# A change to a kernel

A Trainium2 kernel in raw Bass. Each change is traced through the code before it is run; then its result is given, and at the end why.

## The inputs

From the reference program:

~~~python
D_MODEL = 1024
BATCH = 1
SEQ = 256
DEPTH = 1
DEC_BATCH = 8
DEC_SEQ = 8
PAST_LEN = 2048
PAGE_SIZE = 128
D_MIX = D_MODEL
CONV_W = D_MIX // 2
CONV_GROUPS = 8
CONV_K = 3
LRU_W = D_MIX - CONV_W
LRU_HEADS = 8
LRU_HEAD_DIM = LRU_W // LRU_HEADS
LRU_CONV_K = 4
LRU_C = 8.0
N_EXPERTS = 32
TOP_K = 4
D_FF = D_MODEL
SWIGLU_LIMIT = 7.0
SWIGLU_ALPHA = 1.702
MOE_BLOCK = 128
LN_EPS = 1e-5
RMS_EPS = 1e-6
DEEPNORM_ALPHA = (2.0 * DEPTH) ** 0.25
DEEPNORM_BETA = (8.0 * DEPTH) ** -0.25
IN_COLS = 3 * CONV_W + 2 * LRU_W
kernel_name = "hybrid_conv_rglru_moe_decoder_step"
~~~

The reference program's inputs, by name, type and shape:

~~~text
x_prompt: float32 [1, 256, 1024]
x_sample: float32 [8, 8, 1024]
state_conv_a: float32 [1, 8, 2, 512]
state_conv_b: float32 [1, 8, 3, 512]
state_lru_h: float32 [1, 8, 512]
w_in: float32 [1, 1024, 2560]
conv_a_w: float32 [1, 3, 512]
conv_b_w: float32 [1, 4, 512]
conv_b_b: float32 [1, 512]
lru_wa: float32 [1, 8, 64, 64]
lru_ba: float32 [1, 512]
lru_wi: float32 [1, 8, 64, 64]
lru_bi: float32 [1, 512]
lru_lambda: float32 [1, 512]
gn_a: float32 [1, 512]
gn_b: float32 [1, 512]
w_out: float32 [1, 1024, 1024]
ln1_g: float32 [1, 1024]
ln1_b: float32 [1, 1024]
router_w: float32 [1, 1024, 32]
router_b: float32 [1, 32]
exp_w_gate: float32 [1, 32, 1024, 1024]
exp_b_gate: float32 [1, 32, 1024]
exp_w_up: float32 [1, 32, 1024, 1024]
exp_b_up: float32 [1, 32, 1024]
exp_w_down: float32 [1, 32, 1024, 1024]
exp_b_down: float32 [1, 32, 1024]
ln2_g: float32 [1, 1024]
ln2_b: float32 [1, 1024]
~~~

## The kernel

This version passes the check below. Parts that the changes do not touch are left out, as marked.

~~~python
import math
from contextlib import ExitStack
import concourse.bass as bass
from concourse import mybir
P = 128
D = 1024
CH = D // P
SEQ = 256
NB, DS = 8, 8
T = SEQ + NB * DS
TILES = [(0, 128), (128, 128), (256, 64)]
CW = 512
CT = CW // P
HIST = 3
SEG = HIST + DS
S0 = HIST + SEQ
FW = S0 + NB * SEG
OW = FW - HIST
NE, TOPK = 32, 4
UT = 64
MAXU = NE + T * TOPK // UT
TABW = MAXU + 2
HALF = D // 2
SLOTW = 4 * D
NSLOT = 6
ALPHA = 2.0 ** 0.25
LIMIT, SWISH = 7.0, 1.702
LN_EPS, RMS_EPS = 1e-5, 1e-6
LRU_C = 8.0
GELU_A, GELU_B = 0.044715, math.sqrt(2.0 / math.pi)
ROW_WA, ROW_WB, ROW_CB, ROW_BA, ROW_BI, ROW_LAM, ROW_GA, ROW_GB = 0, 3, 7, 8, 9, 10, 11, 12
ROW_SA, ROW_SB, ROW_H0, ROWS = 13, 29, 53, 61
OUT_PA, OUT_PB, OUT_PH, OUT_SA, OUT_SB, OUT_SH, OUTS = 0, 2, 5, 6, 22, 46, 54
IN_GROUPS = [(3, 3), (4, 4), (2, 5), (0, 3), (1, 4)]
LRU_BANKS = [(4, 5), (6, 1), (0, 0)]
CONV_BANKS = [(2, 3), (4, 5), (0, 0)]
LOGIT_BANKS = [1, 7, 3]
SUM_BANKS = [(5, 6), (7, 4), (1, 1)]
SUM_ORDER = (0, 2, 1)
PRIOR = [0, 0, 0, 3, 2, 2]
def hybrid_layer(nc, a):
    fp32, bf16 = mybir.dt.float32, mybir.dt.bfloat16
    i32, u32 = mybir.dt.int32, mybir.dt.uint32
    ALU, ACT, AX = mybir.AluOpType, mybir.ActivationFunctionType, mybir.AxisListType
    with ExitStack() as ctx:
        def sb(name, shape, dt=fp32):
            return ctx.enter_context(nc.sbuf_tensor(name, shape, dt))
        def sem(name):
            return ctx.enter_context(nc.semaphore(name))
        ring = sb("ring", [P, NSLOT, SLOTW])
        x = sb("x", [P, 3, D])
        xT = sb("xT", [P, CH, T])
        ident = sb("ident", [P, P])
        ones = sb("ones", [P, P])
        ones_bf = sb("ones_bf", [P, P], bf16)
        earlier_bf = sb("earlier_bf", [P, P], bf16)
        four_ident = sb("four_ident", [P, NE])
        half_sel = sb("half_sel", [2, P])
        part_sel = sb("part_sel", [66, P], bf16)
        bias_parts = sb("bias_parts", [66, 2, HALF], bf16)
        iota_i = sb("iota_i", [P, P], i32)
        iota_e = sb("iota_e", [P, NE])
        unit_base = sb("unit_base", [P, TABW])
        unit_steps = sb("unit_steps", [P, T // UT - 1])
        iota_s = sb("iota_s", [P, UT])
        part_1 = sb("part_1", [P, 1])
        router_w = sb("router_w", [P, CH, NE])
        router_b = sb("router_b", [P, NE])
        ln_g = sb("ln_g", [P, D])
        ln_b = sb("ln_b", [P, D])
        stats = sb("stats", [P, 3, 12])
        mean_var = sb("mean_var", [P, 3, 2])
        rstd = sb("rstd", [P, 3])
        shift = sb("shift", [P, 3])
        unit_expert = sb("unit_expert", [1, TABW], i32)
        units_through = sb("units_through", [1, NE], i32)
        last_unit = sb("last_unit", [1, 1], i32)
        AREA = 15600
        area = sb("area", [P, AREA])
        at = [0]
        def carve(parts, *dims, dt=fp32):
            n = math.prod(dims)
            v = area[0:parts, at[0]:at[0] + n]
            at[0] += n
            assert at[0] <= AREA, at[0]
            if dt != fp32:
                v = v.bitcast(dt)
            if len(dims) == 2:
                v = v.rearrange("p (a b) -> p a b", b=dims[1])
            elif len(dims) == 3:
                v = v.rearrange("p (a b c) -> p a b c", b=dims[1], c=dims[2])
            return v
# ... lines 93 to 97 left out
        mult = carve(P, CT, OW)
# ... lines 99 to 115 left out
        at[0] = 0
        total = carve(P, 3, D)
        logit_part = carve(P, 3, P)
        logits = carve(P, 3, NE)
# ... lines 120 to 139 left out
        xTu = carve(P, HALF)
# ... lines 141 to 148 left out
        bank = [ctx.enter_context(nc.psum_tensor(f"bank{i}", [P, 512], fp32)) for i in range(8)]
        S = {n: sem(n) for n in (
# ... lines 151 to 165 left out
        x_in, x1_ok, ln2_ok = ([sem(f"{n}{t}") for t in range(3)] for n in ("x_in", "x1_ok", "ln2_ok"))
# ... lines 167 to 173 left out
        def slot_src(s, e):
            m = experts[s // 2]
            rows = m[e, (s % 2) * HALF:(s % 2 + 1) * HALF, :] if isinstance(e, int) else \
                m[bass.ds(e, 1), (s % 2) * HALF:(s % 2 + 1) * HALF, :].rearrange("o k n -> (o k) n")
            return rows.rearrange("(c p) n -> p c n", p=P)
        def slot(s):
            return ring[:, s, :].rearrange("p (c n) -> p c n", n=D)
        def sample_cols(v_, j):
            w_ = v_[:, j, S0:OW]
            return bass.AP(tensor=w_.tensor, offset=w_.offset, ap=[w_.ap[0], (SEG, NB), (1, DS)])
        @block.sync
        def _(sp):
            for t, (t0, n) in enumerate(TILES):
                src = a["x_prompt"][0, t0:t0 + n, :] if t < 2 else a["x_sample"].rearrange("b s d -> (b s) d")
                sp.dma_start(x[0:n, t, :], src).then_inc(x_in[t], 16)
            for i, (g, s) in enumerate(IN_GROUPS[:3]):
                first_col = g * CW
                if i == 0:
                    first_col += 2 * P
                    sp.dma_start(ring[:, s, :].rearrange("p (c n) -> p c n", n=CW)[:, :, 0:2 * P],
                                 w_in_v[:, :, g * CW:first_col]).then_inc(S["first_cols"], 16)
                if i == 1:
                    sp.wait_ge(S["params_in"], 16 * 11)
                sp.dma_start(ring[:, s, :].rearrange("p (c n) -> p c n", n=CW)[:, :, first_col - g * CW:CW],
                             w_in_v[:, :, first_col:(g + 1) * CW]).then_inc(slot_loaded[s], 16)
            for s in range(3):
                sp.dma_start(slot(s), slot_src(s, 0)).then_inc(slot_loaded[s], 16)
            for i, (g, s) in enumerate(IN_GROUPS[3:]):
                sp.wait_ge(S["proj_done"], CT * (i + 1))
                sp.dma_start(ring[:, s, :].rearrange("p (c n) -> p c n", n=CW),
                             w_in_v[:, :, g * CW:(g + 1) * CW]).then_inc(slot_loaded[s], 16)
            sp.wait_ge(S["proj_done"], 3 * CT)
            sp.dma_start(slot(5), w_out_v[:, CT:CH, :]).then_inc(slot_loaded[5], 16)
            sp.wait_ge(S["proj_done"], 4 * CT)
            sp.dma_start(slot(3), w_out_v[:, 0:CT, :]).then_inc(slot_loaded[3], 16)
            for s, done, count in ((4, "proj_done", 5 * CT), (5, "lru_psum", 3), (3, "out_psum", 3)):
                sp.wait_ge(S[done], count)
                sp.dma_start(slot(s), slot_src(s, 0)).then_inc(slot_loaded[s], 16)
            for t in range(3):
                sp.wait_ge(x1_ok[t], 1)
            for v, name in ((ln_g, "ln2_g"), (ln_b, "ln2_b")):
                sp.dma_start(v[:, :], a[name].partition_broadcast(P).rearrange("p o n -> p (o n)"))\
                    .then_inc(S["ln2_in"], 16)
            sp.wait_ge(S["tab_ok"], 1)
            def expert_load(e, before):
                used = sp.value_load(units_through[0:1, before], min_val=1, max_val=MAXU)
                for s in range(NSLOT):
                    sp.wait_ge(half_used[s // 2] if s % 2 == 0 else S[product_done[s // 2]], used)
                    sp.dma_start(slot(s), slot_src(s, e)).then_inc(slot_loaded[s], 16)
            expert_load(1, slice(0, 1))
            with sp.Fori(2, NE) as e:
                expert_load(e, bass.ds(e - 1, 1))
            for t in (1, 0, 2):
                t0, n = TILES[t]
                sp.wait_ge(ln2_ok[t], 1)
                dst = a["y_prompt"][0, t0:t0 + n, :] if t < 2 else a["y_sample"].rearrange("b s d -> (b s) d")
                sp.dma_start(dst, total[0:n, t, :]).then_inc(S["out_dma"], 16)
            sp.wait_ge(S["out_dma"], 48)
            sp.wait_ge(S["states_dma"], 96)
        @block.gpsimd
        def _(pool):
            g = nc.gpsimd
            step = [0]
            def settle(ins):
                step[0] += 1
                ins.then_inc(S["pool_step"], 1)
                pool.wait_ge(S["pool_step"], step[0])
            settle(g.memset(ident[:, :], 0.0))
            g.affine_select(out=ident[:, :], in_=ident[:, :], compare_op=ALU.not_equal, fill=1.0, base=0,
                            pattern=[[-1, P]], channel_multiplier=1).then_inc(S["ident_ok"], 1)
            g.memset(ones[:, :], 1.0).then_inc(S["consts_ok"], 1)
            settle(g.memset(ones_bf[:, :], 1.0))
            g.affine_select(out=earlier_bf[:, :], in_=ones_bf[:, :], compare_op=ALU.is_gt, fill=0.0, base=0,
                            pattern=[[1, P]], channel_multiplier=-1).then_inc(S["consts_ok"], 1)
            pool.wait_ge(S["consts_ok"], 2)
            settle(g.affine_select(out=half_sel[:, :], in_=ones[0:2, :], compare_op=ALU.is_ge, fill=0.0,
                                   base=0, pattern=[[1, P]], channel_multiplier=-UT))
            g.affine_select(out=half_sel[:, :], in_=half_sel[:, :], compare_op=ALU.is_ge, fill=0.0,
                            base=UT - 1, pattern=[[-1, P]], channel_multiplier=UT).then_inc(S["consts_ok"], 1)
            settle(g.iota(iota_i[:, :], pattern=[[1, P]], base=0, channel_multiplier=0))
            g.tensor_copy(iota_e[:, :], iota_i[:, 0:NE]).then_inc(S["consts_ok"], 1)
            g.tensor_copy(iota_s[:, :], iota_i[:, 0:UT]).then_inc(S["consts_ok"], 1)
            g.tensor_scalar(unit_steps[:, :], iota_i[:, 1:T // UT], UT, None, ALU.mult).then_inc(S["consts_ok"], 1)
            g.memset(bias_parts[:, :, :], 0.0).then_inc(S["parts_zero"], 1)
            g.memset(part_sel[:, :], 0.0).then_inc(S["parts_zero"], 1)
            pool.wait_ge(S["parts_zero"], 2)
            pool.wait_ge(S["consts_ok"], 6)
            for i, p in enumerate((0, 32, 64)):
                g.tensor_copy(part_sel[p:p + 2, :], half_sel[:, :]).then_inc(S["sel_ok"], 1)
                pool.wait_ge(S["sel_ok"], i + 1)
            settle(g.iota(iota_i[:, 0:TABW], pattern=[[UT, TABW]], base=1, channel_multiplier=0))
            settle(g.tensor_copy(unit_base[:, :], iota_i[:, 0:TABW]))
            settle(g.iota(iota_i[:, 0:1], pattern=[[1, 1]], base=1, channel_multiplier=1))
            g.tensor_copy(part_1[:, :], iota_i[:, 0:1]).then_inc(S["consts_ok"], 1)
            pool.wait_ge(S["chan_ok"], 1)
            samples = slice(S0, FW)
            for j in range(CT):
                last = g.tensor_copy(
                    xl_pad[:, j, samples].rearrange("p (b s) -> p b s", s=SEG)[:, :, 0:3],
                    chan[:, j, ROW_SB:ROW_SB + 3 * NB].rearrange("p (b k) -> p b k", k=3))
                last = g.tensor_copy(
                    cv_pad[:, j, samples].rearrange("p (b s) -> p b s", s=SEG)[:, :, 1:3],
                    chan[:, j, ROW_SA:ROW_SA + 2 * NB].rearrange("p (b k) -> p b k", k=2))
                last.then_inc(S["hist_ok"], 1)
            def put(col, n, src):
                return g.tensor_copy(states[:, :, col:col + n], src)
            def put_samples(j, col, n, src, first_col):
                return g.tensor_copy(
                    states[:, j, col:col + n * NB].rearrange("p (b k) -> p b k", k=n),
                    src.rearrange("p (b s) -> p b s", s=SEG)[:, :, first_col:first_col + n])
# ... lines 284 to 290 left out
                g.tensor_copy(states[:, j, OUT_SH:OUT_SH + NB], xc[:, j, S0 + DS - 1:OW:SEG])
            pool.wait_ge(S["cv_ok"], 4 * 2)
            put(OUT_PA, 2, cv_pad[:, :, S0 - 2:S0])
            for j in range(CT):
                last = put_samples(j, OUT_SA, 2, cv_pad[:, j, samples], SEG - 2)
            last.then_inc(S["states_ok"], 1)
            pool.wait_ge(S["ln1_in"], 32)
            pool.wait_ge(S["norm_ok"], 1)
            settle(g.tensor_tensor(x[:, 0, :], x[:, 0, :], ln_g[:, :], ALU.mult))
            g.tensor_tensor(x[:, 0, :], x[:, 0, :], ln_b[:, :], ALU.add).then_inc(x1_ok[0], 1)
            def bias_load(e, m, s):
                src = biases[m][e, :].rearrange("(h n) -> h n", h=2) if isinstance(e, int) else \
                    biases[m][bass.ds(e, 1), :].rearrange("o (h n) -> (o h) n", h=2)
                pool.dma_start(bias_rows[0:2, m, :], src).then_inc(S[s], 16)
            pool.wait_ge(S["states_dma"], 96)
            def load_gu(e):
                bias_load(e, 0, "gu_bias_in")
                bias_load(e, 1, "gu_bias_in")
            def split(count):
                whole, rest = bias_rows[0:2, 0:2, :], bias_rows[32:34, 0:2, :]
                g.tensor_copy(bias_parts[0:2, :, :], whole).then_inc(S["high_ok"], 1)
                pool.wait_ge(S["parts_zero"], 2)
                pool.wait_ge(S["high_ok"], count)
                g.tensor_tensor(rest, whole, bias_parts[0:2, :, :], ALU.subtract).then_inc(S["rest_ok"], 1)
                pool.wait_ge(S["parts_zero"], 2)
                pool.wait_ge(S["rest_ok"], count)
                g.tensor_copy(bias_parts[32:34, :, :], rest).then_inc(S["mid_ok"], 1)
                pool.wait_ge(S["parts_zero"], 2)
                pool.wait_ge(S["mid_ok"], count)
                g.tensor_tensor(bias_parts[64:66, :, :], rest, bias_parts[32:34, :, :], ALU.subtract)\
                    .then_inc(S["gu_split"], 1)
            load_gu(0)
            bias_load(0, 2, "down_bias_in")
            pool.wait_ge(S["gu_bias_in"], 32)
            split(1)
            pool.wait_ge(S["tab_ok"], 1)
            n_unit = pool.value_load(units_through[0:1, NE - 1:NE], min_val=NE, max_val=MAXU)
            e = pool.value_load(unit_expert[0:1, 1:2], min_val=0, max_val=NE - 1)
            pool.wait_ge(S["gu_split"], 1)
            load_gu(e)
            with pool.Fori(0, n_unit) as u:
                e_down = pool.value_load(unit_expert[0:1, bass.ds(u + 1, 1)], min_val=0, max_val=NE - 1)
                e_gu = pool.value_load(unit_expert[0:1, bass.ds(u + 2, 1)], min_val=0, max_val=NE - 1)
                gu_in, used, splits = pool.to_reg(u * 32 + 64), pool.to_reg(u + 1), pool.to_reg(u + 2)
                pool.wait_ge(S["tab_ok"], 1)
                pool.wait_ge(S["gu_bias_in"], gu_in)
                pool.wait_ge(S["gu_bias_used"], used)
                split(splits)
                pool.wait_ge(S["tab_ok"], 1)
                pool.wait_ge(S["gu_split"], splits)
                load_gu(e_gu)
                pool.wait_ge(S["tab_ok"], 1)
                pool.wait_ge(S["down_bias_used"], used)
                bias_load(e_down, 2, "down_bias_in")
            pool.wait_ge(S["gu_bias_in"], n_unit * 32 + 64)
            pool.wait_ge(S["down_bias_in"], n_unit * 16 + 16)
            pool.wait_ge(S["ln2_in"], 32)
            pool.wait_ge(S["ln2_norm"], 1)
            settle(g.tensor_tensor(total[:, 0, :], total[:, 0, :], ln_g[:, :], ALU.mult))
            g.tensor_tensor(total[:, 0, :], total[:, 0, :], ln_b[:, :], ALU.add).then_inc(ln2_ok[0], 1)
        @block.scalar
        def _(act):
            s_ = nc.scalar
            step = [0]
            def settle(ins):
                step[0] += 1
                ins.then_inc(S["act_step"], 1)
                act.wait_ge(S["act_step"], step[0])
            for row, name, n in ((ROW_WA, "conv_a_w", 3), (ROW_WB, "conv_b_w", 4)):
                act.dma_start(params[row:row + n, :], a[name][0]).then_inc(S["params_in"], 16)
            for row, name in ((ROW_CB, "conv_b_b"), (ROW_BA, "lru_ba"), (ROW_BI, "lru_bi"), (ROW_LAM, "lru_lambda"),
                              (ROW_GA, "gn_a"), (ROW_GB, "gn_b")):
                act.dma_start(params[row:row + 1, :], a[name]).then_inc(S["params_in"], 16)
# ... lines 364 to 393 left out
            def gate_sigmoids(j):
                act.wait_ge(S["gates_psum"], j + 1)
                s_.activation(decay[:, j, :], bank[4][:, 0:OW], ACT.Sigmoid, bias=chan[:, j, ROW_BA:ROW_BA + 1])
                s_.activation(drive[:, j, :], bank[5][:, 0:OW], ACT.Sigmoid, bias=chan[:, j, ROW_BI:ROW_BI + 1])\
                    .then_inc(S["sig_ok"], 1)
# ... lines 399 to 412 left out
            act.wait_ge(S["xt_psum"], 3)
            for t, (t0, n) in enumerate(TILES):
                last = s_.mul(x[0:n, t, :], x[0:n, t, :], ALPHA)
            last.then_inc(S["x_scaled"], 1)
# ... lines 417 to 442 left out
            def x1t(t):
                act.wait_ge(S["x1t_psum"], t + 1)
                if t < 2:
                    for h_ in range(2):
                        last = s_.copy(xT[:, 4 * h_:4 * h_ + 4, t * P:(t + 1) * P],
                                       bank[((2, 3), (4, 5))[t][h_]][:, :].rearrange("p (c n) -> p c n", c=4))
                else:
                    last = s_.copy(xT[:, :, 2 * P:T], bank[0][:, :].rearrange("p (c n) -> p c n", c=CH))
                last.then_inc(S["x1t_act"], 1)
            def logit_parts(t):
                n = TILES[t][1]
                act.wait_ge(S["part_psum"], t + 1)
                s_.copy(logit_part[:, t, 0:n], bank[LOGIT_BANKS[t]][:, 0:n]).then_inc(S["part_ok"], 1)
# ... lines 456 to 473 left out
            for t, (t0, n) in enumerate(TILES):
                act.wait_ge(x1_ok[t], 1)
                s_.mul(total[0:n, t, :], x[0:n, t, :], ALPHA).then_inc(S["scaled_ok"], 1)
            act.wait_ge(S["gathered"], 1)
            s_.copy(x_rows, bank[3][:, :]).then_inc(S["rows_ok"], 1)
            act.wait_ge(S["xu_psum"], 1)
            s_.copy(xTu, bank[3][:, :]).then_inc(S["xu_ok"], 1)
            act.wait_ge(S["tab_ok"], 1)
            n_unit = act.value_load(units_through[0:1, NE - 1:NE], min_val=NE, max_val=MAXU)
            with act.Fori(0, n_unit) as u:
# ... lines 484 to 491 left out
                act.wait_ge(S["xu_psum"], u + 2)
                s_.copy(xTu, bank[3][:, :]).then_inc(S["xu_ok"], 1)
                act.wait_ge(S["y_done"], u + 1)
                s_.copy(y_rows, bank[2][:, :]).then_inc(S["y_ok"], 1)
            for t, (t0, n) in enumerate(TILES):
                act.wait_ge(S["ln2_var"], t + 1)
                s_.activation(rstd[0:n, t:t + 1], rstd[0:n, t:t + 1], ACT.Sqrt).then_inc(S["ln2_rstd"], 1)
                if t == 0:
                    act.wait_ge(S["shift_ok"], 2)
# ... lines 501 to 503 left out
        def _(dve):
            v = nc.vector
            step = [0]
            def settle(ins):
                step[0] += 1
                ins.then_inc(S["dve_step"], 1)
                dve.wait_ge(S["dve_step"], step[0])
# ... lines 511 to 535 left out
            dve.wait_ge(S["lam_exp"], 1)
            v.tensor_scalar(w, q, 1.0, None, ALU.add).then_inc(S["lam_w"], 1)
            dve.wait_ge(S["lam_w"], 1)
            settle(v.tensor_scalar(d, w, -1.0, None, ALU.add))
# ... lines 540 to 549 left out
            v.tensor_scalar(lam8[:, 0, :], res, -LRU_C, None, ALU.mult)
            v.tensor_scalar(lam8[:, 1, :], res, LRU_C, None, ALU.mult).then_inc(S["lam_ok"], 1)
            dve.wait_ge(S["hist_ok"], CT)
            dve.wait_ge(S["pads_ok"], 1)
# ... lines 554 to 571 left out
            def masked_v(j):
                dve.wait_ge(S["proj_done"], 3 * CT + j + 1)
                v.tensor_tensor(cv_pad[:, j, HIST:S0], bank[j][:, 0:SEQ], gate_c[:, j, 0:SEQ], ALU.mult)\
                    .then_inc(S["cv_ok"], 1)
                v.tensor_tensor(cv_pad[:, j, S0:FW].rearrange("p (b s) -> p b s", s=SEG)[:, :, HIST:SEG],
                                bank[j][:, SEQ:T].rearrange("p (b s) -> p b s", s=DS),
                                gate_c[:, j, SEQ:T].rearrange("p (b s) -> p b s", s=DS), ALU.mult)\
                    .then_inc(S["cv_ok"], 1)
            dve.wait_ge(S["ath_ok"], CT)
            settle(v.tensor_tensor(tmp, decay, decay, ALU.mult))
            v.scalar_tensor_tensor(mult, tmp, 1.0, mult, ALU.add, ALU.mult).then_inc(S["one_m"], 1)
            settle(v.tensor_tensor(drive, drive, xc, ALU.mult))
            dve.wait_ge(S["c_ok"], CT)
# ... lines 585 to 593 left out
            v.tensor_tensor_scan(h, decay.rearrange("p c w -> p (c w)"), drive.rearrange("p c w -> p (c w)"),
                                 0.0, ALU.mult, ALU.add).then_inc(S["h_ok"], 1)
            masked_v(1)
            dve.wait_ge(S["h_ok"], 1)
# ... lines 598 to 607 left out
            def conv_a_tile(j):
                dve.wait_ge(S["cv_ok"], 2 * (j + 1))
                settle(v.tensor_scalar(conv_a[:, j, :], cv_pad[:, j, 1:1 + OW], chan[:, j, ROW_WA:ROW_WA + 1],
                                       None, ALU.mult))
                for k in range(1, 3):
                    last = v.scalar_tensor_tensor(conv_a[:, j, :], cv_pad[:, j, 1 + k:1 + k + OW],
                                                  chan[:, j, ROW_WA + k:ROW_WA + k + 1], conv_a[:, j, :],
                                                  ALU.mult, ALU.add)
                    if k == 1:
                        settle(last)
                last.then_inc(S["conv_ok"], 1)
            def gated_a(j):
                dve.wait_ge(S["proj_done"], 4 * CT + j + 1)
                dve.wait_ge(S["gained_ok"], j + 1)
                for dst, conv, s in ((mixT[:, j, :], conv_gained, "bank_dve"), (plain_a[:, j, 0:T], conv_a, "plain_ok")):
                    v.tensor_tensor(dst[:, 0:SEQ], bank[j][:, 0:SEQ], conv[:, j, 0:SEQ], ALU.mult)
                    v.tensor_tensor(dst[:, SEQ:T].rearrange("p (b s) -> p b s", s=DS),
                                    bank[j][:, SEQ:T].rearrange("p (b s) -> p b s", s=DS), sample_cols(conv, j),
                                    ALU.mult).then_inc(S[s], 1)
# ... lines 627 to 630 left out
            def inv_rms_in(col, s):
                for n, c0, c1 in ((P, col, col + 2), (UT, col + 2, col + 3)):
                    last = v.tensor_scalar(rms[0:n, c0:c1], bank[7][0:n, c0:c1], 1.0 / CW, RMS_EPS, ALU.mult, ALU.add)
                settle(last)
                v.reciprocal(rms[:, col:col + 2], rms[:, col:col + 2])
                v.reciprocal(rms[0:UT, col + 2:col + 3], rms[0:UT, col + 2:col + 3]).then_inc(S[s], 1)
# ... lines 637 to 642 left out
            def add_product(t, banks, col, s):
                n = TILES[t][1]
                for h_ in range(2):
                    src = banks[h_][0:n, :] if t < 2 else banks[h_][UT * h_:UT * h_ + UT, :]
                    last = v.scalar_tensor_tensor(x[0:n, t, h_ * 512:(h_ + 1) * 512], src, rms[0:n, col + t:col + t + 1],
                                                  x[0:n, t, h_ * 512:(h_ + 1) * 512], ALU.mult, ALU.add)
                last.then_inc(S[s], 1)
# ... lines 650 to 657 left out
            dve.wait_ge(S["rmsa_ok"], 1)
            def moments(src, t, n, s):
                v.bn_stats(stats[0:n, t, 0:6], src[0:n, t, 0:512])
                settle(v.bn_stats(stats[0:n, t, 6:12], src[0:n, t, 512:1024]))
                settle(v.bn_aggr(mean_var[0:n, t, :], stats[0:n, t, :].rearrange("p (a b) -> p a b", b=6)))
                settle(v.tensor_scalar(rstd[0:n, t:t + 1], mean_var[0:n, t, 1:2], LN_EPS, None, ALU.add))
                v.reciprocal(rstd[0:n, t:t + 1], rstd[0:n, t:t + 1]).then_inc(S[s], 1)
            def offset(t):
                v.scalar_tensor_tensor(shift[:, t:t + 1], mean_var[:, t, 0:1], -1.0, rstd[:, t:t + 1],
                                       ALU.mult, ALU.mult).then_inc(S["shift_ok"], 1)
            def affine(dst, t, n, centred, count, root, s):
                v.scalar_tensor_tensor(dst[0:n, t, :], dst[0:n, t, :], mean_var[0:n, t, 0:1], ln_g[0:n, :],
                                       ALU.subtract, ALU.mult).then_inc(S[centred], 1)
                dve.wait_ge(S[centred], count)
                dve.wait_ge(S[root], t + 1)
                v.scalar_tensor_tensor(dst[0:n, t, :], dst[0:n, t, :], rstd[0:n, t:t + 1], ln_b[0:n, :],
                                       ALU.mult, ALU.add).then_inc(s, 1)
            dve.wait_ge(S["ln1_in"], 32)
            def residual(t):
                n = TILES[t][1]
                dve.wait_ge(S["out_psum"], t + 1)
                dve.wait_ge(S["lru_left"], t + 1)
                add_product(t, [bank[i] for i in CONV_BANKS[t]], 3, "resid_ok")
                dve.wait_ge(S["resid_ok"], t + 1)
                moments(x, t, n, "var_ok")
            def best_experts(t):
                n = TILES[t][1]
                dve.wait_ge(S["logit_psum"], t + 1)
                settle(v.tensor_tensor(logits[0:n, t, :], bank[LOGIT_BANKS[t]][0:n, 0:NE], router_b[0:n, :], ALU.add))
                settle(v.max(top_v[0:n, t, :], logits[0:n, t, :]))
                v.tensor_scalar(gsum[0:n, t:t + 1], top_v[0:n, t, 0:1], -1.0, None, ALU.mult).then_inc(S["top_ok"], 1)
                settle(v.max_index(top_i[0:n, t, :].bitcast(u32), top_v[0:n, t, :], logits[0:n, t, :]))
                settle(v.tensor_copy(top_f[0:n, t, :], top_i[0:n, t, 0:TOPK].bitcast(u32)))
                hot = onehot[0:n, t, :].rearrange("p (k e) -> p k e", e=NE)
                settle(v.tensor_tensor(hot, iota_e[0:n, :].unsqueeze(1).to_broadcast([n, TOPK, NE]),
                                       top_f[0:n, t, :].unsqueeze(2).to_broadcast([n, TOPK, NE]), ALU.is_equal))
                settle(v.reduce_sum(chosen_f[0:n, t, :], hot.rearrange("p k e -> p e k"), AX.X))
                v.tensor_copy(chosen[0:n, t, :], chosen_f[0:n, t, :]).then_inc(S["chosen_ok"], 1)
            def normed_gates(t):
                n = TILES[t][1]
                dve.wait_ge(S["exp_ok"], t + 1)
                settle(v.reciprocal(gsum[0:n, 3 + t:4 + t], gsum[0:n, 3 + t:4 + t]))
                settle(v.tensor_scalar(gates[0:n, t, :], gates[0:n, t, :], gsum[0:n, 3 + t:4 + t], None, ALU.mult))
            residual(0)
            dve.wait_ge(S["states_ok"], 1)
# ... lines 703 to 708 left out
            residual(1)
            affine(x, 1, P, "centred_ok", 1, "rstd_ok", x1_ok[1])
            residual(2)
            affine(x, 2, UT, "centred_ok", 2, "rstd_ok", x1_ok[2])
            dve.wait_ge(S["router_in"], 32)
            best_experts(0)
# ... lines 715 to 718 left out
            counts = bank[6][:, 3 * NE:4 * NE]
            settle(v.tensor_tensor(more, counts.unsqueeze(2).to_broadcast([P, NE, T // UT - 1]),
                                   unit_steps[:, :].unsqueeze(1).to_broadcast([P, NE, T // UT - 1]), ALU.is_gt))
            settle(v.reduce_sum(n_more, more, AX.X))
            settle(v.tensor_tensor_scan(ends[:, 1:NE + 1], n_more, ones[:, 0:NE], 0.0, ALU.add, ALU.add))
            v.tensor_copy(units_through[:, :], ends[0:1, 1:NE + 1])
            v.tensor_scalar(last_unit[:, :], ends[0:1, NE:NE + 1], -1.0, None, ALU.add)
            v.tensor_scalar(ended, ends[:, 1:NE + 1], part_1[:, 0:1], None, ALU.is_lt)
            settle(v.scalar_tensor_tensor(pos, ends[:, 0:NE].unsqueeze(1).to_broadcast([P, 3, NE]), float(UT),
                                          bank[6][:, 0:3 * NE].rearrange("p (t e) -> p t e", e=NE),
                                          ALU.mult, ALU.add))
            v.reduce_sum(expert_col, ended, AX.X).then_inc(S["expert_col_ok"], 1)
            settle(v.scalar_tensor_tensor(place, pos, 1.0, chosen_f, ALU.add, ALU.mult))
            def members(e, u):
                for t in range(3):
                    last = v.tensor_scalar(member[:, t, :], iota_s[:, :], unit_base[:, u], place[:, t, e],
                                           ALU.add, ALU.is_equal)
                last.then_inc(S["member_ok"], 1)
            def gated_members(e):
                for t in range(3):
                    last = v.tensor_scalar(gated[:, t, :].rearrange("p (h s) -> p h s", h=2),
                                           member[:, t, :].unsqueeze(1).to_broadcast([P, 2, UT]),
                                           gate_of[:, t, e], None, ALU.mult)
                last.then_inc(S["gated_ok"], 1)
            members(slice(0, 1), slice(0, 1))
            normed_gates(1)
            normed_gates(2)
            picks = picked.rearrange("p t (k e) -> p t k e", e=NE)
            settle(v.tensor_tensor(picks, onehot.rearrange("p t (k e) -> p t k e", e=NE),
                                   gates.unsqueeze(3).to_broadcast([P, 3, TOPK, NE]), ALU.mult))
            settle(v.reduce_sum(gate_of, picks.rearrange("p t k e -> p t e k"), AX.X))
            dve.wait_ge(S["member_ok"], 1)
            gated_members(slice(0, 1))
            dve.wait_ge(S["expert_psum"], 1)
            v.tensor_scalar(unit_expert[:, :], bank[7][0:1, 0:TABW], float(NE - 1), None, ALU.min)\
                .then_inc(S["tab_ok"], 1)
            dve.wait_ge(S["tab_ok"], 1)
            dve.wait_ge(S["scaled_ok"], 3)
            dve.sem_inc(S["gate_free"], 1)
            n_last = dve.value_load(last_unit[0:1, 0:1], min_val=NE - 1, max_val=MAXU - 1)
            def add_results(u):
                for i, t in enumerate(SUM_ORDER):
                    n = TILES[t][1]
                    dve.wait_ge(S["combined"], u * 3 + (i + 1))
                    for h_ in range(2):
                        b = bank[SUM_BANKS[t][h_]]
                        src = b[0:n, :] if t < 2 else b[UT * h_:UT * h_ + UT, :]
                        cols = slice(h_ * HALF, (h_ + 1) * HALF)
                        last = v.tensor_tensor(total[0:n, t, cols], src, total[0:n, t, cols], ALU.add)
                    last.then_inc(S["total_ok"], 1)
            def unit(u, next_expert, next_unit):
                dve.wait_ge(S["gate_done"], u + 1)
                v.tensor_scalar(g_min, bank[0][:, :], LIMIT, None, ALU.min).then_inc(S["gate_free"], 1)
                dve.wait_ge(S["gated_ok"], u + 1)
                members(next_expert, next_unit)
                dve.wait_ge(S["sig_done"], u + 1)
                v.tensor_tensor(g_min, g_min, sig, ALU.mult).then_inc(S["glu_ok"], 1)
                dve.wait_ge(S["up_done"], u + 1)
                v.tensor_scalar(up_clip, bank[1][:, :], LIMIT, -LIMIT, ALU.min, ALU.max).then_inc(S["up_free"], 1)
                dve.wait_ge(S["up_free"], u + 1)
                dve.wait_ge(S["glu_ok"], u + 1)
                v.scalar_tensor_tensor(hid, up_clip, 1.0, g_min, ALU.add, ALU.mult).then_inc(S["hid_ok"], 1)
                dve.wait_ge(S["spread_psum"], u + 1)
                dve.wait_ge(S["member_ok"], u + 2)
                gated_members(next_expert)
            second = dve.value_load(unit_expert[0:1, 1:2], min_val=0, max_val=NE - 1)
            unit(0, bass.ds(second, 1), slice(1, 2))
            with dve.Fori(0, n_last) as before:
                e = dve.value_load(unit_expert[0:1, bass.ds(before + 2, 1)], min_val=0, max_val=NE - 1)
                add_results(before)
                unit(before + 1, bass.ds(e, 1), bass.ds(before + 2, 1))
            add_results(n_last)
            dve.wait_ge(S["ln2_in"], 32)
            for t, (t0, n) in enumerate(TILES):
                if t == 0:
                    dve.wait_ge(S["total_ok"], n_last * 3 + 3)
                moments(total, t, n, "ln2_var")
                if t == 0:
                    dve.wait_ge(S["ln2_rstd"], 1)
                    offset(0)
                else:
                    affine(total, t, n, "ln2_centred", t, "ln2_rstd", ln2_ok[t])
        @block.tensor
        def _(pe):
            mm = nc.tensor.matmul
            pe.wait_ge(S["ident_ok"], 1)
            for t, (t0, n) in enumerate(TILES):
                pe.wait_ge(x_in[t], 16)
                for c in range(CH):
                    b, col = (2 * t + c // 4, (c % 4) * P) if t < 2 else (4, c * n)
                    last = nc.tensor.transpose(bank[b][:, col:col + n], x[0:n, t, c * P:(c + 1) * P],
                                               ident[0:n, 0:n])
                last.then_inc(S["xt_psum"], 1)
            pe.wait_ge(S["xt_dve"], 3)
            def by_channel():
                pe.wait_ge(S["params_in"], 16 * 11)
                for j in range(CT):
                    last = nc.tensor.transpose(bank[6][:, j * 64:j * 64 + ROWS], params[:, j * P:(j + 1) * P],
                                               ident[0:ROWS, 0:ROWS])
                last.then_inc(S["chan_psum"], 1)
            def gate_products(j):
                pe.wait_ge(S["xc_ok"], j + 1)
                if j:
                    pe.wait_ge(S["sig_ok"], j)
                mm(bank[4][:, 0:OW], wa_bd[:, j, :], xc[:, j, :], start=True, stop=True)
                mm(bank[5][:, 0:OW], wi_bd[:, j, :], xc[:, j, :], start=True, stop=True)\
                    .then_inc(S["gates_psum"], 1)
            def sum_squares(col, ok, s):
                pe.wait_ge(S[ok], 1)
                for t, (t0, n) in enumerate(TILES):
                    for j in range(CT):
                        last = mm(bank[7][0:n, col + t:col + t + 1], tmp[:, j, t0:t0 + n], ones[:, 0:1],
                                  start=j == 0, stop=j == CT - 1)
                last.then_inc(S[s], 1)
            freed = {1: ("xl_ok", 1), 2: ("gl_ok", 1), 3: ("c_ok", 1), 4: ("cv_ok", 2)}
            seen = [0] * NSLOT
            for gi, (g, s) in enumerate(IN_GROUPS):
                seen[s] += 1
                w = ring[:, s, :].rearrange("p (c n) -> p c n", n=CW)
                for j in range(CT):
                    if gi == 0 and j == 0:
                        pe.wait_ge(S["first_cols"], 16)
                    elif j == (2 if gi == 0 else 0):
                        pe.wait_ge(slot_loaded[s], 16 * seen[s])
                    if gi:
# ... lines 844 to 858 left out
            def out_product(t, banks, grp, s):
                t0, n = TILES[t]
                sides = [(h_, c) for h_ in range(2) for c in range(CT)] if t < 2 else \
                    [(h_, c) for c in range(CT) for h_ in range(2)]
                for h_, c in sides:
                    out = bank[banks[h_]][0:n, :] if t < 2 else bank[banks[h_]][UT * h_:UT * h_ + UT, :]
                    last = mm(out, mixT[:, grp * CT + c, t0:t0 + n], slot(s)[:, c, h_ * 512:(h_ + 1) * 512],
                              start=c == 0, stop=c == CT - 1, skip_group_check=t == 2)
                return last
# ... lines 868 to 878 left out
            for t in range(3):
                if t:
                    pe.wait_ge(S["lru_left"], (None, 1, 3)[t])
                out_product(t, CONV_BANKS[t], 0, 3).then_inc(S["out_psum"], 1)
                if t == 0:
# ... lines 884 to 891 left out
            def x1t(t):
                t0, n = TILES[t]
                pe.wait_ge(x1_ok[t], 1)
                for c in range(CH):
                    b, col = ((2, 4)[t] + c // 4, (c % 4) * P) if t < 2 else (0, c * n)
                    last = nc.tensor.transpose(bank[b][:, col:col + n], x[0:n, t, c * P:(c + 1) * P],
                                               ident[0:n, 0:n])
                last.then_inc(S["x1t_psum"], 1)
            def router(t):
                t0, n = TILES[t]
                pe.wait_ge(S["x1t_act"], t + 1)
                for c in range(CH):
                    j = c % 4
                    last = mm(bank[LOGIT_BANKS[t]][j * NE:(j + 1) * NE, 0:n], router_w[:, c, :], xT[:, c, t0:t0 + n],
                              start=c < 4, stop=c >= 4, tile_position=(0, j * NE), skip_group_check=True)
                last.then_inc(S["part_psum"], 1)
            def logit_sum(t):
                n = TILES[t][1]
                pe.wait_ge(S["part_ok"], t + 1)
                mm(bank[LOGIT_BANKS[t]][0:n, 0:NE], logit_part[:, t, 0:n], four_ident[:, :], start=True, stop=True)\
                    .then_inc(S["logit_psum"], 1)
# ... lines 913 to 922 left out
            pe.wait_ge(S["chosen_ok"], 3)
            for t, (t0, n) in enumerate(TILES):
                for t2 in range(t):
                    mm(bank[6][:, t * NE:(t + 1) * NE], ones_bf[:, :], chosen[:, t2, :],
                       start=t2 == 0, stop=False)
                mm(bank[6][:, t * NE:(t + 1) * NE], earlier_bf[0:n, :], chosen[0:n, t, :],
                   start=t == 0, stop=True)
            for t, (t0, n) in enumerate(TILES):
                last = mm(bank[6][:, 3 * NE:4 * NE], ones_bf[0:n, :], chosen[0:n, t, :],
                          start=t == 0, stop=t == 2)
            last.then_inc(S["rank_psum"], 1)
            def gather():
                for t, (t0, n) in enumerate(TILES):
                    for side in range(2):
                        last = mm(bank[3][side * UT:(side + 1) * UT, :], member[0:n, t, :],
                                  x[0:n, t, side * HALF:(side + 1) * HALF], start=t == 0, stop=t == 2,
                                  skip_group_check=True)
                last.then_inc(S["gathered"], 1)
            def transposed(b, src, s):
                for c in range(4):
                    last = nc.tensor.transpose(bank[b][:, c * P:(c + 1) * P], src[:, c * P:(c + 1) * P], ident[:, :])
                last.then_inc(S[s], 1)
# ... lines 945 to 950 left out
            transposed(3, x_rows, "xu_psum")
            pe.wait_ge(S["tab_ok"], 1)
            n_last = pe.value_load(last_unit[0:1, 0:1], min_val=NE - 1, max_val=MAXU - 1)
            def product(b, m, left, s, e, between=None):
                for hf in range(2):
                    pe.wait_ge(slot_loaded[2 * m + hf], e * 16 + 16 * (PRIOR[2 * m + hf] + 1))
                    w = slot(2 * m + hf)
                    for c in range(4):
                        lhsT = left[:, c * P + hf * UT:c * P + hf * UT + UT]
                        end = hf == 1 and c == 3
                        for side in range(2):
                            last = mm(bank[b][side * UT:(side + 1) * UT, :], lhsT,
                                      w[:, c, side * HALF:(side + 1) * HALF], start=False, stop=end,
                                      skip_group_check=True)
                    if hf == 0:
                        last.then_inc(half_used[m], 1)
                        if between:
                            between()
                last.then_inc(S[s], 1)
            def biased(b, m):
                sel, rows = (part_sel, bias_parts[:, m, :]) if m < 2 else (half_sel, bias_rows[0:2, m, :])
                return mm(bank[b][:, :], sel[:, :], rows, start=True, stop=False, skip_group_check=True)
            def combine(u):
                pe.wait_ge(S["spread_ok"], u + 1)
                pe.wait_ge(S["y_ok"], u + 1)
                for t in SUM_ORDER:
                    t0, n = TILES[t]
                    for h_ in range(2):
                        b = bank[SUM_BANKS[t][h_]]
                        last = mm(b[0:n, :] if t < 2 else b[UT * h_:UT * h_ + UT, :],
                                  spread[UT * h_:UT * h_ + UT, t0:t0 + n], y_rows[UT * h_:UT * h_ + UT, :],
                                  start=True, stop=True, skip_group_check=True)
                    last.then_inc(S["combined"], 1)
            def unit(u, e, before=None):
                pe.wait_ge(S["xu_ok"], u + 1)
                pe.wait_ge(S["gu_split"], u + 1)
                pe.wait_ge(S["gate_free"], u + 1)
                biased(0, 0)
                product(0, 0, xTu, "gate_done", e, between=None if before is None else lambda: combine(before))
                if before is not None:
                    pe.wait_ge(S["total_ok"], before * 3 + 2)
                biased(1, 1).then_inc(S["gu_bias_used"], 1)
                product(1, 1, xTu, "up_done", e)
                if before is not None:
                    pe.wait_ge(S["total_ok"], before * 3 + 3)
                pe.wait_ge(S["gated_ok"], u + 1)
                for t, (t0, n) in enumerate(TILES):
                    last = nc.tensor.transpose(bank[5][:, t0:t0 + n], gated[0:n, t, :], ident[0:n, 0:n])
                last.then_inc(S["spread_psum"], 1)
                pe.wait_ge(S["member_ok"], u + 2)
                gather()
                pe.wait_ge(S["down_bias_in"], u * 16 + 16)
                biased(2, 2).then_inc(S["down_bias_used"], 1)
                pe.wait_ge(S["hid_ok"], u + 1)
                transposed(4, hid, "hu_psum")
                pe.wait_ge(S["rows_ok"], u + 2)
                transposed(3, x_rows, "xu_psum")
                pe.wait_ge(S["hu_ok"], u + 1)
                product(2, 2, hTu, "y_done", e)
            pe.wait_ge(S["sel_ok"], 3)
            unit(0, 0)
            with pe.Fori(0, n_last) as before:
                e = pe.value_load(unit_expert[0:1, bass.ds(before + 1, 1)], min_val=0, max_val=NE - 1)
                unit(before + 1, e, before)
            combine(n_last)
_INS = ["x_prompt", "x_sample", "state_conv_a", "state_conv_b", "state_lru_h", "w_in", "conv_a_w", "conv_b_w",
        "conv_b_b", "lru_wa", "lru_ba", "lru_wi", "lru_bi", "lru_lambda", "gn_a", "gn_b", "w_out", "ln1_g", "ln1_b",
        "router_w", "router_b", "exp_w_gate", "exp_b_gate", "exp_w_up", "exp_b_up", "exp_w_down", "exp_b_down",
        "ln2_g", "ln2_b"]
_OUTS = [("y_prompt", (1, SEQ, D)), ("y_sample", (NB, DS, D)), ("prompt_conv_a", (1, 1, 2, CW)),
         ("prompt_conv_b", (1, 1, 3, CW)), ("prompt_lru_h", (1, 1, CW)), ("sample_conv_a", (1, NB, 2, CW)),
         ("sample_conv_b", (1, NB, 3, CW)), ("sample_lru_h", (1, NB, CW))]
def kernel(**inputs):
    import numpy as np
    import concourse.bacc as bacc
    from concourse.bass_utils import run_bass_kernel_spmd
    nc = bacc.Bacc("TRN2", target_bir_lowering=False, num_devices=1)
    arrays, args = {}, {}
    for name in _INS:
        v = np.ascontiguousarray(inputs[name])
        arrays[f"in_{name}"] = v
        args[name] = nc.dram_tensor(f"in_{name}", v.shape, mybir.dt.from_np(v.dtype), kind="ExternalInput").ap()
    for name, shape in _OUTS:
        args[name] = nc.dram_tensor(f"out_{name}", shape, mybir.dt.float32, kind="ExternalOutput").ap()
# ... lines 1035 to 1038 left out
~~~

## The check

Each version is built for the chip and then run in the instruction-level simulator with its race detector on. The run must end, and the outputs must be finite and agree with the reference within bounds. A version can fail by a data race, a semaphore race, a deadlock, NaN or inf, wrong values, a read of memory that it has not written, or a refusal by the build. The simulator fills memory that was never written with NaN and refuses most reads of bytes that still belong to an earlier tile.

## Change 1, to the kernel above

~~~diff
--- before.py
+++ after.py
@@ -57,6 +57,7 @@
         four_ident = sb("four_ident", [P, NE])
         half_sel = sb("half_sel", [2, P])
         part_sel = sb("part_sel", [66, P], bf16)
+        zero_col = sb("zero_col", [34, 2])
         bias_parts = sb("bias_parts", [66, 2, HALF], bf16)
         iota_i = sb("iota_i", [P, P], i32)
         iota_e = sb("iota_e", [P, NE])
@@ -255,6 +256,7 @@
             g.tensor_copy(iota_s[:, :], iota_i[:, 0:UT]).then_inc(S["consts_ok"], 1)
             g.tensor_scalar(unit_steps[:, :], iota_i[:, 1:T // UT], UT, None, ALU.mult).then_inc(S["consts_ok"], 1)
             g.memset(bias_parts[:, :, :], 0.0).then_inc(S["parts_zero"], 1)
+            g.memset(zero_col[:, :], 0.0)
             g.memset(part_sel[:, :], 0.0).then_inc(S["parts_zero"], 1)
             pool.wait_ge(S["parts_zero"], 2)
             pool.wait_ge(S["consts_ok"], 6)
@@ -306,15 +308,19 @@
             def load_gu(e):
                 bias_load(e, 0, "gu_bias_in")
                 bias_load(e, 1, "gu_bias_in")
-            def split(count):
+            def split(count, next_expert=None):
+                zero = zero_col[0:2, :].unsqueeze(2).to_broadcast([2, 2, HALF])
+                zero_32 = zero_col[32:34, :].unsqueeze(2).to_broadcast([2, 2, HALF])
                 whole, rest = bias_rows[0:2, 0:2, :], bias_rows[32:34, 0:2, :]
-                g.tensor_copy(bias_parts[0:2, :, :], whole).then_inc(S["high_ok"], 1)
+                g.tensor_tensor(bias_parts[0:2, :, :], whole, zero, ALU.add).then_inc(S["high_ok"], 1)
                 pool.wait_ge(S["parts_zero"], 2)
                 pool.wait_ge(S["high_ok"], count)
                 g.tensor_tensor(rest, whole, bias_parts[0:2, :, :], ALU.subtract).then_inc(S["rest_ok"], 1)
                 pool.wait_ge(S["parts_zero"], 2)
                 pool.wait_ge(S["rest_ok"], count)
-                g.tensor_copy(bias_parts[32:34, :, :], rest).then_inc(S["mid_ok"], 1)
+                if next_expert is not None:
+                    load_gu(next_expert)
+                g.tensor_tensor(bias_parts[32:34, :, :], rest, zero_32, ALU.add).then_inc(S["mid_ok"], 1)
                 pool.wait_ge(S["parts_zero"], 2)
                 pool.wait_ge(S["mid_ok"], count)
                 g.tensor_tensor(bias_parts[64:66, :, :], rest, bias_parts[32:34, :, :], ALU.subtract)\
@@ -335,10 +341,7 @@
                 pool.wait_ge(S["tab_ok"], 1)
                 pool.wait_ge(S["gu_bias_in"], gu_in)
                 pool.wait_ge(S["gu_bias_used"], used)
-                split(splits)
-                pool.wait_ge(S["tab_ok"], 1)
-                pool.wait_ge(S["gu_split"], splits)
-                load_gu(e_gu)
+                split(splits, e_gu)
                 pool.wait_ge(S["tab_ok"], 1)
                 pool.wait_ge(S["down_bias_used"], used)
                 bias_load(e_down, 2, "down_bias_in")
@@ -756,8 +759,8 @@
             dve.wait_ge(S["scaled_ok"], 3)
             dve.sem_inc(S["gate_free"], 1)
             n_last = dve.value_load(last_unit[0:1, 0:1], min_val=NE - 1, max_val=MAXU - 1)
-            def add_results(u):
-                for i, t in enumerate(SUM_ORDER):
+            def add_results(u, order, then=None):
+                for i, t in enumerate(order):
                     n = TILES[t][1]
                     dve.wait_ge(S["combined"], u * 3 + (i + 1))
                     for h_ in range(2):
@@ -766,6 +769,9 @@
                         cols = slice(h_ * HALF, (h_ + 1) * HALF)
                         last = v.tensor_tensor(total[0:n, t, cols], src, total[0:n, t, cols], ALU.add)
                     last.then_inc(S["total_ok"], 1)
+                    if then:
+                        dve.wait_ge(S["total_ok"], u * 3 + (i + 1))
+                        then(t)
             def unit(u, next_expert, next_unit):
                 dve.wait_ge(S["gate_done"], u + 1)
                 v.tensor_scalar(g_min, bank[0][:, :], LIMIT, None, ALU.min).then_inc(S["gate_free"], 1)
@@ -785,19 +791,17 @@
             unit(0, bass.ds(second, 1), slice(1, 2))
             with dve.Fori(0, n_last) as before:
                 e = dve.value_load(unit_expert[0:1, bass.ds(before + 2, 1)], min_val=0, max_val=NE - 1)
-                add_results(before)
+                add_results(before, SUM_ORDER)
                 unit(before + 1, bass.ds(e, 1), bass.ds(before + 2, 1))
-            add_results(n_last)
             dve.wait_ge(S["ln2_in"], 32)
-            for t, (t0, n) in enumerate(TILES):
-                if t == 0:
-                    dve.wait_ge(S["total_ok"], n_last * 3 + 3)
-                moments(total, t, n, "ln2_var")
+            def second_norm(t):
+                moments(total, t, TILES[t][1], "ln2_var")
                 if t == 0:
                     dve.wait_ge(S["ln2_rstd"], 1)
                     offset(0)
                 else:
-                    affine(total, t, n, "ln2_centred", t, "ln2_rstd", ln2_ok[t])
+                    affine(total, t, TILES[t][1], "ln2_centred", t, "ln2_rstd", ln2_ok[t])
+            add_results(n_last, (0, 1, 2), then=second_norm)
         @block.tensor
         def _(pe):
             mm = nc.tensor.matmul
@@ -970,10 +974,10 @@
             def biased(b, m):
                 sel, rows = (part_sel, bias_parts[:, m, :]) if m < 2 else (half_sel, bias_rows[0:2, m, :])
                 return mm(bank[b][:, :], sel[:, :], rows, start=True, stop=False, skip_group_check=True)
-            def combine(u):
+            def combine(u, order):
                 pe.wait_ge(S["spread_ok"], u + 1)
                 pe.wait_ge(S["y_ok"], u + 1)
-                for t in SUM_ORDER:
+                for t in order:
                     t0, n = TILES[t]
                     for h_ in range(2):
                         b = bank[SUM_BANKS[t][h_]]
@@ -986,7 +990,7 @@
                 pe.wait_ge(S["gu_split"], u + 1)
                 pe.wait_ge(S["gate_free"], u + 1)
                 biased(0, 0)
-                product(0, 0, xTu, "gate_done", e, between=None if before is None else lambda: combine(before))
+                product(0, 0, xTu, "gate_done", e, between=None if before is None else lambda: combine(before, SUM_ORDER))
                 if before is not None:
                     pe.wait_ge(S["total_ok"], before * 3 + 2)
                 biased(1, 1).then_inc(S["gu_bias_used"], 1)
@@ -1012,7 +1016,7 @@
             with pe.Fori(0, n_last) as before:
                 e = pe.value_load(unit_expert[0:1, bass.ds(before + 1, 1)], min_val=0, max_val=NE - 1)
                 unit(before + 1, e, before)
-            combine(n_last)
+            combine(n_last, (0, 1, 2))
 _INS = ["x_prompt", "x_sample", "state_conv_a", "state_conv_b", "state_lru_h", "w_in", "conv_a_w", "conv_b_w",
         "conv_b_b", "lru_wa", "lru_ba", "lru_wi", "lru_bi", "lru_lambda", "gn_a", "gn_b", "w_out", "ln1_g", "ln1_b",
         "router_w", "router_b", "exp_w_gate", "exp_b_gate", "exp_w_up", "exp_b_up", "exp_w_down", "exp_b_down",
~~~

### Trace

1. The hunks in order.
- New SBUF tensor `zero_col` [34, 2] fp32.
- New GpSimd `g.memset(zero_col[:, :], 0.0)` between the two `parts_zero` memsets, with no increment.
- `split` takes `next_expert`. Two copies become adds of broadcast `zero` (partitions 0:2) and `zero_32` (partitions 32:34). `load_gu(next_expert)` moves to just after the `rest_ok` wait. This touches `bias_rows`, `bias_parts`, `high_ok`, `rest_ok`, `mid_ok`, `gu_bias_in`.
- Pool loop: the waits on `tab_ok` and `gu_split` and the call `load_gu(e_gu)` are removed.
- `add_results` takes `order` and `then`, and, when `then` is given, adds a wait on `total_ok` per tile.
- The DVE tail becomes `add_results(n_last, (0, 1, 2), then=second_norm)`, after the `ln2_in` wait.
- PE `combine` takes `order`. The loop keeps `SUM_ORDER`, and the last call uses (0, 1, 2): banks (5, 6), (7, 4), (1, 1).

2. Legality of the new operands. `zero_col[0:2, :]` is [2, 2], unsqueezed to [2, 2, 1] and broadcast to [2, 2, 512], the shape of `whole` = `bias_rows[0:2, 0:2, :]`. Both are fp32 in SBUF, which GpSimd may read. In each add the two inputs start on the same partition: 0 for `whole` and `zero`, 32 for `rest` and `zero_32`. The output is bf16, and x + 0.0 rounded to bf16 equals the former cast, so the three parts are unchanged in value. The tensor adds 8 bytes per partition, so no space sum is needed.

3. Is the memset of `zero_col` ordered before its first read? The writer carries no `then_inc`. Its neighbours are `g.memset(bias_parts...).then_inc(S["parts_zero"], 1)` before and `g.memset(part_sel[:, :], 0.0).then_inc(S["parts_zero"], 1)` after, then `pool.wait_ge(S["parts_zero"], 2)`. The value 2 needs both increments, so the `part_sel` memset has completed. The Trainium skill, "GPSIMD Engine Reference", states that an instruction completes when reads and writes are done on all eight cores, writes meaning landed in SBUF, and that core k starts instruction N+1 once it finishes its share of N. `zero_col` spans cores 0 to 2, `part_sel` (66 partitions) cores 0 to 4. Each of cores 0 to 2 therefore finishes its `zero_col` share before its `part_sel` share, and the wait at 2 covers both on the chip. The first read comes in `split(1)`, after that wait and many settled steps. Whether the race detector counts the completion of a later instruction on one engine as covering an earlier one, the Trainium skill does not say; this is the remaining doubt.

4. The moved load: who reads `bias_rows[0:2, 0:2, :]`? `bias_load(e, 0, ...)` and `bias_load(e, 1, ...)` write `bias_rows[0:2, m, :]`, which is `whole`. The readers are the high add (increments `high_ok`) and the subtract (increments `rest_ok`). On trip u, `count` = u + 2, and `pool.wait_ge(S["high_ok"], count)` and `pool.wait_ge(S["rest_ok"], count)` both stand before the DMA issue. `split(1)` raised each to 1, trip 0 raises each to 2, trip 5 to 7. Both reads are complete when the DMA starts. The two instructions after the load read `rest` = `bias_rows[32:34, ...]`, `zero_32` and `bias_parts[32:34]`; the DMA writes partitions 0:2 only. PE reads `bias_rows[0:2, 2, :]` only, a different slice. The write-after-read closes on the `rest_ok` wait.

5. Can `gu_bias_in` be met by the wrong increments? `load_gu(0)` gives 32, waited at 32 before the second load is issued, which gives 64. Trip 0 waits for 0·32 + 64 = 64, then issues the load reaching 96. Trip 1 waits for 96, with only that pair in flight. Trip u always waits before issuing its own pair, and the wait is for the full total. The last trip u = n_unit − 1 leaves n_unit·32 + 64, the value of the final wait.

6. What went with the removed `pool.wait_ge(S["gu_split"], splits)`? It ordered the last instruction of split k (reads `rest` and `bias_parts[32:34]`, writes `bias_parts[64:66]`) before split k+1, whose subtract rewrites `rest` and whose mid add rewrites `bias_parts[32:34]`. Does another chain replace it? Trip u does split u + 2. Trip u + 1 waits `gu_bias_used` ≥ u + 2. PE increments it at `biased(1, 1)` once per unit, so u + 2 is reached in unit u + 1, which opens with `pe.wait_ge(S["gu_split"], u + 1)` in its own index, that is `gu_split` ≥ u + 2. Trip 1 waits for 2, given by unit 1, which waited `gu_split` ≥ 2, the increment of trip 0. The order holds through PE. PE runs units 0 to n_unit − 1, so `gu_bias_used` reaches n_unit, which the last trip needs. Before the loop, `pool.wait_ge(S["gu_split"], 1)` remains. The last split increments `gu_split` to n_unit + 1 with no waiter; the following Pool work touches `total`, `ln_g`, `ln_b` and `bias_rows[0:2, 2, :]`, none of its bytes. The removed `tab_ok` wait is repeated at the head of the trip and after `split`.

7. Does the order agree on PE and DVE? In the loop both use (0, 2, 1). At the tail both use (0, 1, 2): `combined` reaches 3·n_last + 1, + 2, + 3 for tiles 0, 1, 2, and DVE waits `u * 3 + (i + 1)` before reading the same tile. The PE waits `total_ok` ≥ before·3 + 2 and + 3 concern loop units only, whose order is unchanged.

8. Bank conflicts in the last `combine`. It writes 5, 6, then 7, 4, then 1, while DVE reads 5, 6 and later 7, 4: no bank is shared between tiles. Are the banks free? Banks 6 and 7 were read by `add_results(n_last − 1)`, closed by `total_ok` ≥ before·3 + 3 in the last unit. Bank 5 is covered by `spread_ok`, bank 4 by `hu_ok`, bank 1 by `hid_ok`, whose instruction follows the wait on `up_free`. All these waits precede the call's matmuls, whatever its order. The ACT lines for `spread` and `hTu` are left out and unchanged.

9. The interleaved norm. After the adds for tile t, `dve.wait_ge(S["total_ok"], u * 3 + (i + 1))` waits for the second-half add before `moments` reads both halves. The first-half add is an earlier DVE instruction without an increment, so the same wait covers it, by the reasoning of step 3. `ln2_var` counts 1, 2, 3 for tiles 0, 1, 2, matching ACT's `wait_ge(S["ln2_var"], t + 1)`. `ln2_centred` is waited at t = 1, 2 and `ln2_rstd` at t + 1, as incremented. Earlier adds to `total` are ordered before the tail: unit waits such as `glu_ok` follow them on DVE.

10. Deadlock? DVE waits `ln2_rstd` ≥ 1 after tile 0. ACT reaches that Sqrt after its loop, whose last increment `y_ok` precedes the final `combine`. `ln2_in` depends on `x1_ok` only. Pool's final work on `total[:, 0, :]` runs beside DVE adds to tiles 1 and 2, disjoint bytes. No cycle forms.

11. Weighing. No certain fault was found. The moved load closes on `rest_ok`, the removed wait on the chain through `gu_bias_used`. The riskiest new access is the read of `zero_col`, whose writer has no increment; it is closed by `pool.wait_ge(S["parts_zero"], 2)` on the following memset. A reported race there is possible, a build refusal of the broadcast less so. The forecast is a pass.

Verdict before the run: it passes the check (chance of passing: 66 in 100).

### Result

The version failed with a data race.

~~~text
RaceCondition: Serialization hazard (Pool instruction with Q7 core 0 reading SBUF partitions 32-47 then Pool instruction with Q7 core 2 reading SBUF partitions 32-47): the earlier instruction is Pool instruction #290 and engine Pool is only synchronized with Pool instructions through #289 when the current instruction issues; two Q7 cores both reading, or both writing, the same 16 SBUF partitions at the same time can corrupt data and hang the Pool engine (seen on trn2 hardware). Make the Pool engine wait for the earlier instruction's completion before it issues the current one.
Earlier instruction:
I-322 :  PL TensorTensor wait:S[mid_ok]>=R[Pool_tmp_286] out=[dt.bfloat16@bias_parts_set+65536:[[1024, 2], [1, 1024]]] in=[dt.float32@area_set+509200:[[15600, 2], [1, 1024]], dt.bfloat16@bias_parts_set+32768:[[1024, 2], [1, 1024]]] op=AluOpType.subtract  update:S[gu_split]++1
Current instruction:
I-344 :  PL TensorTensor wait:S[ln2_norm]>=1 out=[dt.float32@area_set:[[15600, 128], [1, 1024]]] in=[dt.float32@area_set:[[15600, 128], [1, 1024]], dt.float32@ln_g_set:[[1024, 128], [1, 1024]]] op=AluOpType.mult  update:S[pool_step]++1
~~~

## Trying a fix

The message pairs two Pool instructions: I-322 (#290), the closing subtract of `split`, whose inputs start at partition 32, so core 0 reads partitions 32-47; and I-344, the first `g.tensor_tensor` on `total[:, 0, :]`, whose operands start at partition 0, so core 2 reads 32-47. Pool is known complete only through #289, the mid add that `mid_ok` covers. The change removed `pool.wait_ge(S["gu_split"], splits)`. Between trips, `gu_bias_used` replaces it through PE, but the last trip's split raises `gu_split` to n_unit + 1, which nothing awaits. Step 6 saw this and dismissed it because no bytes overlap in conflict; two reads by different cores suffice. A repair needs a wait for that last increment, or an explicit drain, before the tail's multiply. Waiting after the loop keeps the early load and the lighter trips.

~~~diff
--- before.py
+++ after.py
@@ -348,4 +348,5 @@
             pool.wait_ge(S["gu_bias_in"], n_unit * 32 + 64)
             pool.wait_ge(S["down_bias_in"], n_unit * 16 + 16)
+            pool.wait_ge(S["gu_split"], n_unit + 1)
             pool.wait_ge(S["ln2_in"], 32)
             pool.wait_ge(S["ln2_norm"], 1)
~~~

`split(1)` gives one increment and the n_unit trips one each, so n_unit + 1 is reached exactly and includes I-322; no later increment exists to race with the wait. Its inputs need nothing from the tail, so no cycle forms. Between trips the chain through `gu_bias_used` stands. The remaining risk is a second fault in the DVE tail for tiles 1 and 2, which the stopped run may not have reached. A pass is likely. Chance of passing: 90 in 100.

The patched version passed the check.

The run confirms that the added wait removes the reported hazard, and it reports no second fault in the norm's tail; it tested one version in the simulator, not on a chip. The patch cures the fault, because Pool now waits for the last subtract itself. It gives up only that subtract's overlap with the tail's multiply; the early load and the trips without the removed wait stay.

## Why change 1 failed

Two Q7 cores must not both read, or both write, the same 16 partitions at once: the race report states this rule, and it applied it here to reads of different bytes. The Trainium skill, "GPSIMD Engine Reference", says that consecutive Pool instructions are no barrier between cores. Before the change, the wait with `splits` covered every trip, the last included. On trn2 such a meeting has been seen to corrupt data and hang the engine; whether it occurs depends on timing.

The trace in hindsight. Step 6 reached the place and closed it wrongly: "The last split increments `gu_split` to n_unit + 1 with no waiter; the following Pool work touches `total`, `ln_g`, `ln_b` and `bias_rows[0:2, 2, :]`, none of its bytes." The count was right. The step assumed without checking that shared bytes are the only hazard between two Pool instructions.

The printed code showed that the removed wait was the only one to reach that count, and that the next Pool compute instruction spans all 128 partitions. Step 11's claim that the removed wait closes on the chain through `gu_bias_used` is therefore false for the last trip.

The doubt of steps 3 and 11 concerned the `zero_col` memset, which has no increment. The patched version keeps it as it was, and the check reported no race there.

To carry over. When a change removes a wait of GpSimd on the completion of its own work from a loop, check the last trip separately: find what still orders that trip's last Pool compute instruction before the later ones issue. Count the Q7 cores of each instruction from the start partition of its operand. Where two different cores both read, or both write, the same 16 partitions, the later instruction needs that order even if the two share no byte, as here on partitions 32-47.
